# A change to a kernel

A Trainium2 kernel in raw Bass. Each change is traced through the code before it is run; then its result is given, and at the end why.

## The inputs

From the reference program:

~~~python
D_MODEL = 1024
BATCH = 1
SEQ = 512
DEPTH = 2
A_HEAD_DIM = 64
A_WIDTH = D_MODEL // 2
A_HEADS = A_WIDTH // A_HEAD_DIM
MOBA_BLOCK = 256
MOBA_TOPK = 3
MOBA_Q_CHUNK = 32
B_WIDTH = D_MODEL // 2
B_HEADS = 4
B_HEAD_DIM = B_WIDTH // B_HEADS
B_QKV_BLOCK = 4
B_CONV = 4
MLSTM_CHUNK = 64
C_WIDTH = D_MODEL
C_GROUPS = 8
C_CHUNK = 128
IN_WIDTH = 4 * A_WIDTH + 2 * B_WIDTH
MIX_WIDTH = A_WIDTH + B_WIDTH
N_EVEN = (DEPTH + 1) // 2
N_ODD = DEPTH // 2
NEG = -1e30
kernel_name = "hybrid_moba_mlstm_gmlp_block"
_drawn_inputs = setup_inputs
def setup_inputs(seed: int = 0) -> dict:
    key = jax.random.key(seed)
    ks = jax.random.split(key, 24)
    def nrm(k, shape, sc):
        return jax.random.normal(k, shape, jnp.float32) * sc
    nblk = B_WIDTH // B_QKV_BLOCK
    i_bias = nrm(ks[15], (N_EVEN, B_HEADS), 0.1)
    f_bias = jnp.linspace(3.0, 6.0, B_HEADS, dtype=jnp.float32)[None, :] + nrm(ks[16], (N_EVEN, B_HEADS), 0.1)
    return {
        "x": nrm(ks[0], (BATCH, SEQ, D_MODEL), 1.0),
        "c": nrm(ks[1], (BATCH, D_MODEL), 1.0),
        "ln_g": 1.0 + nrm(ks[2], (DEPTH, D_MODEL), 0.1),
        "ada_w": nrm(ks[3], (DEPTH, D_MODEL, 3 * D_MODEL), 0.5 * D_MODEL ** -0.5),
        "ada_b": nrm(ks[4], (DEPTH, 3 * D_MODEL), 0.02),
        "w_in": nrm(ks[5], (DEPTH, D_MODEL, IN_WIDTH), D_MODEL ** -0.5),
        "w_out": nrm(ks[6], (DEPTH, MIX_WIDTH, D_MODEL), MIX_WIDTH ** -0.5),
        "a_q_g": 1.0 + nrm(ks[7], (N_EVEN, A_HEAD_DIM), 0.1),
        "a_k_g": 1.0 + nrm(ks[8], (N_EVEN, A_HEAD_DIM), 0.1),
        "b_conv_w": nrm(ks[9], (N_EVEN, B_CONV, B_WIDTH), B_CONV ** -0.5),
        "b_conv_b": nrm(ks[10], (N_EVEN, B_WIDTH), 0.02),
        "b_wq": nrm(ks[11], (N_EVEN, nblk, B_QKV_BLOCK, B_QKV_BLOCK), B_QKV_BLOCK ** -0.5),
        "b_wk": nrm(ks[12], (N_EVEN, nblk, B_QKV_BLOCK, B_QKV_BLOCK), B_QKV_BLOCK ** -0.5),
        "b_wv": nrm(ks[13], (N_EVEN, nblk, B_QKV_BLOCK, B_QKV_BLOCK), B_QKV_BLOCK ** -0.5),
        "b_w_gates": nrm(ks[14], (N_EVEN, 3 * B_WIDTH, 2 * B_HEADS), (3 * B_WIDTH) ** -0.5),
        "b_b_gates": jnp.concatenate([i_bias, f_bias], axis=-1),
        "b_out_g": 1.0 + nrm(ks[17], (N_EVEN, B_WIDTH), 0.1),
        "b_skip": 1.0 + nrm(ks[18], (N_EVEN, B_WIDTH), 0.1),
        "c_ln_g": 1.0 + nrm(ks[19], (N_ODD, C_WIDTH), 0.1),
        "c_ln_b": nrm(ks[20], (N_ODD, C_WIDTH), 0.02),
        "c_ws": nrm(ks[21], (N_ODD, C_GROUPS, C_CHUNK, C_CHUNK), C_CHUNK ** -0.5),
        "c_bs": 1.0 + nrm(ks[22], (N_ODD, C_GROUPS, C_CHUNK), 0.1),
    }
def setup_inputs(seed=0):
    import zlib
    import numpy as np
    out = dict(_drawn_inputs(seed))
    spreads = {}
    factors = {'a_q_g': 8.0,
     'a_k_g': 8.0,
     'b_conv_b': 8.0,
     'b_out_g': 3.857,
     'b_skip': 6.013,
     'c_ln_g': 5.084,
     'c_ln_b': 39.653,
     'c_bs': 3.663}
    for name, (base, spread) in spreads.items():
        noise = np.random.default_rng([zlib.crc32(name.encode()), seed]).standard_normal(out[name].shape)
        drawn = base * np.exp(spread * noise) if base else spread * noise
        out[name] = jnp.asarray(drawn.astype(out[name].dtype))
    for name, factor in factors.items():
        out[name] = (out[name] * factor).astype(out[name].dtype)
    return out
~~~

## The kernel

This version passes the check below. Parts that the changes do not touch are left out, as marked.

~~~python
from contextlib import ExitStack
import concourse.bass as bass
from concourse import mybir
F32 = mybir.dt.float32
F32R = mybir.dt.float32r
BF16 = mybir.dt.bfloat16
ALU = mybir.AluOpType
ACT = mybir.ActivationFunctionType
AX_X = mybir.AxisListType.X
P = 128
D = 1024
T = 512
KT = D // P
NT = T // P
CH = 512
KH = 4
AH = 8
DA = 64
MH = 4
VP = 130
# ... lines 21 to 26 stand in the diff
    ("in", 0, 5, (0, 1), "feature", "bz"), ("in", 0, 0, (0, 1), "token", "aq"),
    ("in", 0, 1, (0, 1), "token", "ak"), ("in", 0, 2, (0, 1), "token", "av"),
# ... lines 29 to 34 left out
HALVES = [(c, kh) for c in range(len(CHUNKS)) for kh in CHUNKS[c][3]]
NHALF = len(HALVES)
ADA_FIRST = [(0, 2), (0, 3), (0, 0), (0, 1)]
ADA_LATER = [(0, 4), (0, 5), (1, 2), (1, 3), (1, 0), (1, 1), (1, 4), (1, 5)]
# ... lines 39 to 55 stand in the diff
ROWS = {}
for _name, _rows in (("ada_b", 48), ("ln_g", 16), ("conv_w", 16), ("conv_b", 4), ("out_g", 4),
                     ("skip", 4), ("c_ln_g", 8), ("q_g", 1), ("k_g", 1)):
    ROWS[_name] = (sum(r for _, r in ROWS.values()), _rows)
NROWS = sum(r for _, r in ROWS.values())
# ... lines 61 to 75 left out
def build(nc, x, c, ln_g, ada_w, ada_b, w_in, w_out, a_q_g, a_k_g, b_conv_w, b_conv_b, b_wq, b_wk, b_wv,
          b_w_gates, b_b_gates, b_out_g, b_skip, c_ln_g, c_ln_b, c_ws, c_bs, out):
    with ExitStack() as ctx:
        def sb(name, shape, dt=F32):
            return ctx.enter_context(nc.sbuf_tensor(name, shape, dt))
        def sem(name):
            return ctx.enter_context(nc.semaphore(name))
        acc = [ctx.enter_context(nc.psum_tensor(f"acc{g}", [P, 512], F32)) for g in range(4)]
        work = [ctx.enter_context(nc.psum_tensor(f"work{g}", [P, 512], F32)) for g in range(4)]
        raw = sb("raw", [P, RAW, KH, CH])
        w_hi = sb("w_hi", [P, SPLIT, KH, CH], F32R)
        w_lo = sb("w_lo", [P, SPLIT, KH, CH], F32R)
# ... lines 88 to 98 left out
        gate_bc = sb("gate_bc", [P, D])
        ada_row = sb("ada_row", [P, 2, CH])
        ident = sb("ident", [P, P])
# ... lines 102 to 108 left out
        c_pad = sb("c_pad", [P, KT, 32])
        mod = sb("mod", [P, 2, 16])
        gain = sb("gain", [P, 2, 8])
        bg_bc = sb("bg_bc", [P, 8])
        wm = sb("wm", [P, 8, P])
        sg_add = sb("sg_add", [P, 8, P])
# ... lines 115 to 136 left out
        ws_raw = num[:, 0:8, 0:P]
        lnb_bc = vals[:, 0:1024]
        bs_bc = gate_bc[:, :].rearrange("p (g t) -> p g t", g=8)
# ... lines 140 to 143 left out
        rows = probs[:, 2, 0:P]
        c_row = conv[0:KT, 0, 0:P]
        block_diag = wts[:, 512:640].rearrange("p (b o) -> p b o", o=4)
        wqkv = wts[:, 640:688].rearrange("p (m h o) -> p m h o", m=3, h=4)
        wg_pad = num[:, :, :].rearrange("p a b -> p (a b)")[:, 1040:1424].rearrange("p (b r) -> p b r", r=32)
        tmp = conv
        OFF = [0, 512, 896, 1152]
        def col(name, n, k=1):
# ... lines 152 to 158 stand in the diff
        rows_in, x_in, small_in, ws_in, wg_in = (sem("rows_in"), [sem(f"x_in{t}") for t in range(NT)],
# ... lines 160 to 165 stand in the diff
        var_ready = sem("var_ready")
        xt_psum, xt_evac = sem("xt_psum"), sem("xt_evac")
        wm_psum, wm_evac, sg_psum0, sg_ready = sem("wm_psum"), sem("wm_evac"), sem("sg_psum0"), sem("sg_ready")
        ada_evac, modc_psum, mod_ready = sem("ada_evac"), sem("modc_psum"), sem("mod_ready")
        gate_b_in, gate_psum, gate_ready = sem("gate_b_in"), sem("gate_psum"), sem("gate_ready")
# ... lines 171 to 194 left out
        y_exact, y_hi, y_ready = sem("y_exact"), sem("y_hi"), sem("y_ready")
# ... lines 196 to 210 left out
        def landed(eng, item):
            n = PLACE[item]
            eng.wait_ge(raw_in[n % RAW], 16 * (n // RAW + 1))
            return n % RAW
# ... lines 215 to 219 left out
        DVE_CHUNKS = [n for n, ch in enumerate(CHUNKS) if ch[5] in ("y0", "y1")]
        def acc_free(eng, chunk, g):
            before = sum(n < chunk for n in DVE_CHUNKS)
            if chunk in DVE_CHUNKS:
                eng.wait_ge(acc_freed_dve, 4 * before + g + 1)
            else:
                eng.wait_ge(acc_freed_act, 4 * (chunk - before) + g + 1)
# ... lines 227 to 230 left out
        def _(sp):
            for t in range(NT):
                sp.dma_start(xres[:, t, :], x_view[:, t, :]).then_inc(x_in[t], 16)
            for n, (kind, m) in enumerate(STREAM):
                if n >= RAW:
                    before = STREAM[n - RAW]
# ... lines 237 to 243 stand in the diff
                else:
                    chunk, kh = HALVES[m]
                    mat, layer, cc = CHUNKS[chunk][:3]
                    src = w_views[mat][layer][:, KH * kh:KH * kh + KH, CH * cc:CH * cc + CH]
                    if m == 15:
                        sp.wait_ge(s_psum, NU)
                        for t in range(NT):
                            sp.dma_start(xres[:, t, :], x_view[:, t, :]).then_inc(x_in[t], 16)
                sp.dma_start(raw[:, n % RAW, :, :], src).then_inc(raw_in[n % RAW], 16)
            for cc in range(2):
                for t in range(NT):
                    sp.wait_ge(out_ready, 4 * cc + t + 1)
                    sp.dma_start(out_view[:, t, CH * cc:CH * cc + CH],
                                 xres[:, t, CH * cc:CH * cc + CH]).then_inc(stored, 16)
            sp.wait_ge(stored, 16 * 8)
        @block.gpsimd
        def _(pool):
            count = [0]
            def link(ins):
                count[0] += 1
                ins.then_inc(pool_step, 1)
                pool.wait_ge(pool_step, count[0])
            link(pool.memset(ident[:], 0.0))
            pool.affine_select(out=ident[:], in_=ident[:], compare_op=ALU.not_equal, fill=1.0, base=0,
# ... lines 268 to 282 stand in the diff
            link(pool.memset(causal_bf[:], 0.0))
            pool.affine_select(out=causal_bf[:], in_=causal_bf[:], compare_op=ALU.is_ge, fill=NEG, base=0,
                               pattern=[[-1, P]], channel_multiplier=1).then_inc(consts, 1)
# ... lines 286 to 291 stand in the diff
            link(pool.memset(block_diag, 1.0))
# ... lines 293 to 296 left out
            pool.wait_ge(small_in, 16 * 6)
            for m in (2, 0, 1):
# ... lines 299 to 302 left out
                last.then_inc(pool_prep, 1)
            for h in range(MH):
                last = pool.memset(bx[:, h, 0:3], 0.0)
            last.then_inc(pool_prep, 1)
            link(pool.memset(head_sel[:], 0.0))
            pool.affine_select(out=head_sel[:], in_=head_sel[:], compare_op=ALU.not_equal, fill=1.0, base=0,
                               pattern=[[-1, MH], [0, P]], channel_multiplier=1).then_inc(pool_prep, 1)
# ... lines 310 to 312 left out
                                        base=-32 * g, pattern=[[-1, 8]], channel_multiplier=1))
# ... lines 314 to 329 stand in the diff
                    blk = wts[:, OFF[s]:OFF[s] + P]
# ... lines 331 to 334 left out
            for e in range(2):
# ... lines 336 to 343 stand in the diff
                chunk, kh = HALVES[w]
                layout, name = CHUNKS[chunk][4:6]
                first = kh == CHUNKS[chunk][3][0]
                if first and chunk:
                    acc_free(pe, chunk - 1, g)
# ... lines 349 to 354 stand in the diff
                        pe.wait_ge(y_ready, (k - KH if kh else k + KH) + 1)
                    if name == "cv" and chunk == 8 and i == 0 and kh == 0:
# ... lines 357 to 359 left out
                    parts = [(w_hi, act_hi), (w_hi, act_lo), (w_lo, act_hi)]
                    if layout == "token":
                        parts = [(w_hi, act_hi), (w_lo, act_hi), (w_hi, act_lo)]
                    for n, (wp, ap) in enumerate(parts):
# ... lines 364 to 373 left out
            def ada_pair(n, bank):
                for kh in range(2):
                    s = landed(pe, ("ada", 2 * n + kh))
                    for j in range(4):
                        last = pe.matmul(bank[32 * j:32 * j + 32, :], c_pad[:, KH * kh + j, :], raw[:, s, j, :],
                                         start=kh == 0, stop=kh == 1, tile_position=(0, 32 * j))
                        if j == 3 and kh == 0:
# ... lines 381 to 398 stand in the diff
                    n = 2 * t + hf
                    if n >= 4:
                        pe.wait_ge(xt_evac, n - 3)
                    for q in range(4):
# ... lines 403 to 430 stand in the diff
                pe.wait_ge(sg_ready, 2)
                for h in range(4):
                    last = pe.transpose(work[0][:, P * h:P * h + P], wbd[:, 2, h, :], ident[:, :])
                last.then_inc(wvt_psum, 1)
            def gate_eff():
                pe.wait_ge(wvt_ready, 1)
                pe.wait_ge(wg_in, 16)
                for h in range(4):
                    last = pe.matmul(work[1][:, 8 * h:8 * h + 8], wvt[:, h, :], wg_pad[:, 8 + h, 0:8],
# ... lines 440 to 451 left out
            def m_qk(n):
                pe.wait_ge(mv_evac, 4)
                pe.wait_ge(xc_ready, n % 4 + 1)
                pe.wait_ge(pool_prep, 4)
# ... lines 456 to 514 left out
                        last.then_inc(pv_psum, 1)
# ... lines 516 to 522 stand in the diff
                    last = pe.transpose(work[3][:, P * t:P * t + P], num[:, 4 * t + h, 0:P], ident[:, :])
# ... lines 524 to 560 left out
            def a_values(p):
# ... lines 562 to 566 left out
                else:
                    pe.wait_ge(y_exact, 4 + p)
# ... lines 569 to 587 left out
            def h1_transposes(t):
# ... lines 589 to 591 left out
                for k in range(KT):
                    last = pe.transpose(work[k // 4][:, P * (k % 4):P * (k % 4) + P], xn[:, t % 2, P * k:P * k + P],
                                        ident[:, :])
                last.then_inc(h1_psum, 1)
            def spatial(g):
# ... lines 597 to 599 left out
                for t in range(NT):
# ... lines 601 to 607 stand in the diff
                at((2, t), lambda t=t: m_values(t))
# ... lines 609 to 623 left out
            for slot, us in ATT_SLOTS.items():
                for u in us:
                    at(slot, lambda u=u: attention(u))
            for t, slot in enumerate(((15, 2), (15, 3), (16, 0), (16, 1))):
                at(slot, lambda t=t: h1_transposes(t))
# ... lines 629 to 652 stand in the diff
                        job()
        @block.scalar
        def _(act_e):
            count = [0]
            def link(ins):
                count[0] += 1
                ins.then_inc(act_step, 1)
                act_e.wait_ge(act_step, count[0])
            def copy(dst, src):
                return nc.scalar.activation(dst, src, ACT.Copy)
            def rsqrt(y, v, ready, n, done):
                act_e.wait_ge(ready, n)
                link(nc.scalar.activation(y, v, ACT.Ln))
                nc.scalar.activation(y, y, ACT.Exp, scale=-0.5).then_inc(done, 1)
            def split_hi(w):
# ... lines 668 to 690 stand in the diff
            for t in range(NT):
                act_e.wait_ge(x_in[t], 16)
                nc.scalar.activation(act[:, 2 * t:2 * t + 2, :].rearrange("p a b -> p (a b)"), xres[:, t, :], ACT.Square,
# ... lines 694 to 712 stand in the diff
            todo = {}
            def at(slot, job):
# ... lines 715 to 720 stand in the diff
            def gate_act(w, g, k):
                acc_wait(w, g)
                nc.scalar.activation(act[:, k, :], acc[g][:, :], ACT.Silu).then_inc(acc_freed_act, 1)
            def mv_out(t):
                act_e.wait_ge(mv_psum, t + 1)
                if t == 0:
                    act_e.wait_ge(pool_prep, 7)
                copy(mvals[:, t, :, 0:P], work[t % 3][:, :].rearrange("p (h v) -> p h v", h=MH)).then_inc(mv_evac, 1)
            def xc_out(h):
                act_e.wait_ge(conv_step, 12 + h + 1)
                nc.scalar.activation(xc[:, h, :], conv[:, h, :], ACT.Silu).then_inc(xc_ready, 1)
            def mqk_out(n):
                act_e.wait_ge(mqk_psum, n + 1)
                copy((mq if n < 4 else mk)[:, n % 4, :], work[n % 3][:, :]).then_inc(mqk_evac, 1)
            def gates_out():
                act_e.wait_ge(g_psum, 1)
                copy(gates_t[:, :], work[0][:, :]).then_inc(g_evac, 1)
            def gates_log():
                nc.scalar.preload_act_table_set(LNEXP)
                act_e.wait_ge(gt_abs, 1)
                link(nc.scalar.activation(gt[:, 3, :], gt[:, 2, :], ACT.Exp, scale=-1.0))
                nc.scalar.activation(gt[:, 3, :], gt[:, 3, :], ACT.Ln, bias=1.0).then_inc(gt_ln, 1)
            def guard():
                act_e.wait_ge(mc_ready, 1)
                nc.scalar.activation(gt[:, 9, :], gt[:, 7, :], ACT.Exp).then_inc(guard_ready, 1)
            def m_exps(h):
                act_e.wait_ge(mb_psum, h + 1)
# ... lines 748 to 751 left out
            def num_out(h):
                for a in range(2):
                    act_e.wait_ge(pv_psum, 2 * h + a + 1)
                    dst = num[:, :, :].rearrange("p (t h) v -> p t h v", t=NT)[:, 2 * a:2 * a + 2, h, 0:P + 1]
                    src = work[1 + a][:, :].rearrange("p (t v) -> p t v", t=2)[:, :, 0:P + 1]
                    copy(dst, src).then_inc(num_evac, 1)
# ... lines 758 to 767 left out
            def qt_out(p):
                act_e.wait_ge(qt_psum, p + 1)
                for e in range(2):
                    r = slice(64 * e, 64 * e + 64)
                    last = nc.scalar.activation(qt[r, 2 * p + e, :], work[p % 2][r, :], ACT.Copy,
                                                scale=col("q_g", 0)[r])
                last.then_inc(qt_ready, 1)
            def attention(u):
                if u < NU:
# ... lines 777 to 782 left out
                    nc.scalar.activation(probs[:, u % 3, 0:n], work[u % 2][:, 0:n], ACT.Exp, bias=mx[:, 1, u:u + 1],
                                         scale=qs[:, 4, q:q + 1], accum_out=rs[:, 0, u:u + 1]).then_inc(exp_ready, 1)
# ... lines 785 to 792 left out
            def y_hi_part(n):
                k = Y_ORDER[n]
                half_done(act_e, 11)
                act_e.wait_ge(y_exact, n + 1)
                copy(act_hi[:, k, :], act[:, k, :]).then_inc(y_hi, 1)
            def x1_square(t):
                act_e.wait_ge(x1_ready, t + 1)
# ... lines 800 to 802 left out
            def h1_hi_part(t):
                act_e.wait_ge(h1_exact, KT * (t + 1))
                copy(act_hi[:, :, P * t:P * t + P], act[:, :, P * t:P * t + P]).then_inc(h1_hi, 1)
            def gelu_v(w, g):
                cc = (w - 17) // 2
# ... lines 808 to 818 left out
            def silu_z(w, g):
                n = g + 4 * ((w - 25) // 2)
                acc_wait(w, g)
                if n >= 4:
                    act_e.wait_ge(z1_exact, n - 3)
                nc.scalar.activation(tmp[:, n % 4, :], acc[g][:, :], ACT.Silu).then_inc(acc_freed_act, 1)
            def z1_hi_part(k):
# ... lines 826 to 831 stand in the diff
                at((3, g), lambda g=g: gate_act(3, g, g))
# ... lines 833 to 871 left out
            at((16, 1), lambda: h1_hi_part(3))
# ... lines 873 to 880 stand in the diff
                if w == 12:
                    for job in todo.get((w, -1), []):
                        job()
                if w + 1 < NHALF:
                    split_hi(w + 1)
# ... lines 886 to 889 left out
        def _(dve):
            v_e = nc.vector
            count = [0]
            def link(ins):
                count[0] += 1
                ins.then_inc(dve_step, 1)
                dve.wait_ge(dve_step, count[0])
            def refine(y, v, t):
                link(v_e.tensor_tensor(t, y, y, ALU.mult))
                link(v_e.tensor_tensor(t, t, v, ALU.mult))
                link(v_e.tensor_scalar(t, t, -0.5, 1.5, ALU.mult, ALU.add))
                link(v_e.tensor_tensor(y, y, t, ALU.mult))
# ... lines 902 to 910 stand in the diff
                dst = mod[:, layer, 4 * cc:4 * cc + 4]
                ins = v_e.tensor_tensor(dst, work[2 + n % 2 if n < 4 else 3][:, 0:4], col("ada_b", 24 * layer + 4 * cc, 4), ALU.add)
                if cc >= 2:
                    link(ins)
                    ins = v_e.scalar_tensor_tensor(out=gain[:, layer, 4 * cc - 8:4 * cc - 4], in0=dst, scalar=1.0,
                                                   in1=col("ln_g", 8 * layer + 4 * cc - 8, 4), op0=ALU.add,
                                                   op1=ALU.mult)
                ins.then_inc(mod_ready, 1)
# ... lines 919 to 925 stand in the diff
            refine(rms[:, 2, 0:4], rms[:, 1, 0:4], rms[:, 3, 0:4])
            for t in range(NT):
                v_e.tensor_scalar(xres[:, t, :], xres[:, t, :], rms[:, 2, t:t + 1], None, ALU.mult).then_inc(xn_ready, 1)
            dve.wait_ge(rows_t, 1)
# ... lines 930 to 942 stand in the diff
            dve.wait_ge(xt_evac, 8)
            def h_part(k):
                v_e.tensor_scalar(act[:, k, :], act[:, k, :], gain[:, 0, k:k + 1], mod[:, 0, k:k + 1], ALU.mult,
                                  ALU.add).then_inc(h_exact, 1)
            def h_lo_part(k):
                dve.wait_ge(h_hi, k + 1)
                minus(act_lo[:, k, :], act[:, k, :], act_hi[:, k, :]).then_inc(h_ready, 1)
# ... lines 950 to 956 left out
            def at(slot, job):
                todo.setdefault(slot, []).append(job)
# ... lines 959 to 964 stand in the diff
                                work[1][:, 0:32].rearrange("p (h r) -> p h r", h=4)).then_inc(eff_ready, 1)
            def conv_tap(j, h):
                w = col("conv_w", 4 * j + h)
                if j == 0:
                    dve.wait_ge(acc_freed_act, h + 1)
                    dve.wait_ge(pool_prep, 5)
                    ins = v_e.tensor_scalar(conv[:, h, :], bx[:, h, 0:T], w, col("conv_b", h), ALU.mult, ALU.add)
                else:
                    dve.wait_ge(conv_step, 4 * (j - 1) + h + 1)
                    ins = v_e.scalar_tensor_tensor(out=conv[:, h, :], in0=bx[:, h, j:j + T], scalar=w,
                                                   in1=conv[:, h, :], op0=ALU.mult, op1=ALU.add)
                ins.then_inc(conv_step, 1)
# ... lines 977 to 979 left out
                    last = v_e.tensor_scalar(xc[:, h, :], xc[:, h, :], col("skip", h), None, ALU.mult)
                last.then_inc(skip_done, 1)
            def gates_add():
                dve.wait_ge(gt_psum, 1)
                for m in range(2):
                    ins = v_e.tensor_tensor(
# ... lines 986 to 991 left out
            def log_forget():
# ... lines 993 to 998 left out
                v_e.tensor_tensor(pre[:, 3, :], pre[:, 2, :], gt[:, 4, 8:12], ALU.add).then_inc(lf_ready, 1)
# ... lines 1000 to 1029 left out
            def head_stats(h):
                dve.wait_ge(num_evac, 2 * h + 2)
                for t in range(NT):
                    ins = v_e.bn_stats(st6[:, 4 * t + h, :], num[:, 4 * t + h, 0:P])
                link(ins)
                for t in range(NT):
                    ins = v_e.bn_aggr(mv2[:, 4 * t + h, :], st6[:, 4 * t + h, :])
# ... lines 1037 to 1070 left out
                v_e.tensor_scalar(kt[:, p, :], work[p % 2][:, :], col("k_g", 0), None, ALU.mult).then_inc(kt_ready, 1)
# ... lines 1072 to 1075 left out
                v_e.scalar_tensor_tensor(out=xc[:, h, :], in0=work[3][:, :], scalar=col("out_g", h), in1=xc[:, h, :],
                                         op0=ALU.mult, op1=ALU.add).then_inc(yb_part, 1)
# ... lines 1078 to 1113 left out
            def residual(w, g, done):
                cc = CHUNKS[HALVES[w][0]][2]
# ... lines 1116 to 1121 left out
                ins = v_e.tensor_tensor(xres[:, g, CH * cc:CH * cc + CH], xres[:, g, CH * cc:CH * cc + CH],
# ... lines 1123 to 1135 left out
            def h1_part(t):
                dve.wait_ge(h1_psum, t + 1)
                dve.wait_ge(mod_ready, 8)
                for k in range(KT):
                    v_e.tensor_scalar(act[:, k, P * t:P * t + P], work[k // 4][:, P * (k % 4):P * (k % 4) + P],
                                      gain[:, 1, k:k + 1], mod[:, 1, k:k + 1], ALU.mult, ALU.add).then_inc(h1_exact, 1)
            def h1_lo_part(t):
                dve.wait_ge(h1_hi, t + 1)
                cs = slice(P * t, P * t + P)
                minus(act_lo[:, :, cs], act[:, :, cs], act_hi[:, :, cs]).then_inc(h1_ready, 1)
            def cv_stats(w, g):
                cc = (w - 17) // 2
                dve.wait_ge(acc_freed_act, 24 + 4 * cc + g + 1)
                ins = v_e.bn_stats(st6[:, 2 * g + cc, :], vg[:, g, CH * cc:CH * cc + CH])
                if cc:
                    link(ins)
                    ins = v_e.bn_aggr(mv2[:, g, :], st6[:, 2 * g:2 * g + 2, :].rearrange("p a b -> p (a b)"))
                    link(ins)
            def cv_norm():
                v_e.tensor_scalar(rms[:, 1, 0:4], mv2[:, 0:4, 1], 1e-5, None, ALU.add).then_inc(cvar_ready, 1)
# ... lines 1156 to 1160 left out
            def spatial_out(g):
                dve.wait_ge(sg_psum, g + 1)
                t3 = probs[:, g % 3, :].rearrange("p (t q) -> p t q", t=NT)
                link(v_e.scalar_tensor_tensor(out=t3, in0=work[g % 3][:, :].rearrange("p (t q) -> p t q", t=NT),
                                              scalar=col("c_ln_g", g),
                                              in1=sg_add[:, g:g + 1, :].to_broadcast((P, NT, P)), op0=ALU.mult,
                                              op1=ALU.add))
# ... lines 1168 to 1171 left out
                dve.wait_ge(us_ready, n + 1)
                v_e.tensor_tensor(act[:, n, :], act[:, n, :], tmp[:, n % 4, :], ALU.mult).then_inc(z1_exact, 1)
# ... lines 1174 to 1181 stand in the diff
                at((9, g), lambda g=g: square_sums(4 + g))
# ... lines 1183 to 1259 left out
~~~

## The check

Each version is built for the chip and then run in the instruction-level simulator with its race detector on. The run must end, and the outputs must be finite and agree with the reference within bounds. A version can fail by a data race, a semaphore race, a deadlock, NaN or inf, wrong values, a read of memory that it has not written, or a refusal by the build. The simulator fills memory that was never written with NaN and refuses most reads of bytes that still belong to an earlier tile.

## Change 1, to the kernel above

~~~diff
--- before.py
+++ after.py
@@ -21,6 +21,7 @@
 NEG = -1e30
 RAW = 3
 SPLIT = 2
+PARTS = 2
 LNEXP = "natural_log_exp_and_others"
 CHUNKS = [
     ("in", 0, 4, (0, 1), "feature", "bx"), ("in", 0, 3, (0, 1), "feature", "az"),
@@ -39,17 +40,16 @@
 ADA = ADA_FIRST + ADA_LATER
 GATE_ITEMS = [n for n, (_, cc) in enumerate(ADA) if cc >= 4]
 MOD_ITEMS = [n for n, (_, cc) in enumerate(ADA) if cc < 4]
-ADA_SLOT = {n: (2 * (n - 4), 1) for n in range(4, 12)} | {10: (13, 0), 11: (14, 1)}
-ADA_USE_SLOT = {n: (s, g + 1) for n, (s, g) in ADA_SLOT.items()} | {10: (16, 2), 11: (17, 2)}
+ADA_LANDS = {4: 1, 5: 2, 6: 4, 7: 5, 8: 10, 9: 11, 10: 14, 11: 16}
+ADA_USE_SLOT = {4: (2, 3), 5: (4, 2), 6: (5, 3), 7: (6, 3), 8: (10, 3), 9: (13, 0), 10: (17, 0), 11: (19, 0)}
 def plan_stream():
     stream = [("ada", n) for n in range(2 * len(ADA_FIRST))]
     stream.insert(4, ("w", 0))
-    ada = 2 * len(ADA_FIRST)
     for w in range(1, NHALF):
         stream.append(("w", w))
-        if w % 2 == 1 and ada < 2 * len(ADA):
-            stream += [("ada", ada), ("ada", ada + 1)]
-            ada += 2
+        for n, after in ADA_LANDS.items():
+            if after == w:
+                stream += [("ada", 2 * n), ("ada", 2 * n + 1)]
     return stream
 STREAM = plan_stream()
 PLACE = {item: n for n, item in enumerate(STREAM)}
@@ -152,7 +152,7 @@
             r = ROWS[name][0] + n
             return cols[:, r:r + k]
         raw_in = [sem(f"raw_in{s}") for s in range(RAW)]
-        ada_used = sem("ada_used")
+        ada_mult, ada_used = sem("ada_mult"), sem("ada_used")
         w_hi_ready, w_lo_ready = sem("w_hi_ready"), sem("w_lo_ready")
         even_half_done, acc_ready = sem("even_half_done"), sem("acc_ready")
         acc_freed_act, acc_freed_dve = sem("acc_freed_act"), sem("acc_freed_dve")
@@ -160,6 +160,7 @@
                                                  sem("small_in"), sem("ws_in"), sem("wg_in"))
         consts, pool_step, dve_step, act_step = sem("consts"), sem("pool_step"), sem("dve_step"), sem("act_step")
         wg_zero, pool_prep = sem("wg_zero"), sem("pool_prep")
+        rows_in_pool = sem("rows_in_pool")
         rows_t, cols_ready = sem("rows_t"), sem("cols_ready")
         c_in, c_psum, c_ready = sem("c_in"), sem("c_psum"), sem("c_ready")
         ss_ready, ln_ready, xn_ready = sem("ss_ready"), sem("ln_ready"), sem("xn_ready")
@@ -237,7 +238,7 @@
                     if before[0] == "ada":
                         sp.wait_ge(ada_used, before[1] + 1)
                     else:
-                        sp.wait_ge(w_lo_ready, before[1] + 1)
+                        sp.wait_ge(w_lo_ready, PARTS * (before[1] + 1))
                 if kind == "ada":
                     layer, cc = ADA[m // 2]
                     src = ada_views[layer][:, KH * (m % 2):KH * (m % 2) + KH, CH * cc:CH * cc + CH]
@@ -268,15 +269,14 @@
                                pattern=[[-1, P]], channel_multiplier=1).then_inc(consts, 1)
             link(pool.memset(c_pad[:], 0.0))
             pool.memset(ones[:], 1.0).then_inc(consts, 1)
-            link(pool.memset(wg_pad, 0.0))
-            pool.dma_start(wg_pad[:, :, 0:8], b_w_gates[0].rearrange("(b p) r -> p b r", p=P)).then_inc(wg_in, 16)
-            pool.dma_start(ws_raw, c_ws[0].rearrange("g t s -> t g s")).then_inc(ws_in, 16)
-            pool.dma_start(lnb_bc, c_ln_b[0:1, :].to_broadcast((P, D))).then_inc(small_in, 16)
-            pool.dma_start(gate_bc[:, :], c_bs[0:1].rearrange("a g t -> a (g t)").to_broadcast((P, D))).then_inc(small_in, 16)
-            pool.dma_start(bg_bc[:, :], b_b_gates[0:1, :].to_broadcast((P, 8))).then_inc(small_in, 16)
-            for m, w in enumerate((b_wq, b_wk, b_wv)):
-                pool.dma_start(wqkv[:, m, :, :],
-                               w[0].rearrange("(h b) i o -> (b i) h o", h=4)).then_inc(small_in, 16)
+            for name, a in (("conv_w", b_conv_w[0]), ("conv_b", b_conv_b), ("out_g", b_out_g), ("skip", b_skip),
+                            ("c_ln_g", c_ln_g)):
+                r, n = ROWS[name]
+                pool.dma_start(rows[r:r + n, :], a.rearrange("l (j f) -> (l j) f", f=P)).then_inc(rows_in_pool, 16)
+            for name, a in (("q_g", a_q_g), ("k_g", a_k_g)):
+                r = ROWS[name][0]
+                for e in range(2):
+                    pool.dma_start(rows[r:r + 1, DA * e:DA * e + DA], a).then_inc(rows_in_pool, 16)
             link(pool.memset(ident_bf[:], 0.0))
             pool.affine_select(out=ident_bf[:], in_=ident_bf[:], compare_op=ALU.not_equal, fill=1.0, base=0,
                                pattern=[[-1, P]], channel_multiplier=1).then_inc(consts, 1)
@@ -286,6 +286,16 @@
             link(pool.memset(upper[:], 1.0))
             pool.affine_select(out=upper[:], in_=upper[:], compare_op=ALU.is_ge, fill=0.0, base=0,
                                pattern=[[1, P]], channel_multiplier=-1).then_inc(consts, 1)
+            link(pool.memset(wg_pad, 0.0))
+            landed(pool, ("ada", 2 * len(ADA_FIRST) - 2))
+            pool.dma_start(wg_pad[:, :, 0:8], b_w_gates[0].rearrange("(b p) r -> p b r", p=P)).then_inc(wg_in, 16)
+            pool.dma_start(ws_raw, c_ws[0].rearrange("g t s -> t g s")).then_inc(ws_in, 16)
+            pool.dma_start(lnb_bc, c_ln_b[0:1, :].to_broadcast((P, D))).then_inc(small_in, 16)
+            pool.dma_start(gate_bc[:, :], c_bs[0:1].rearrange("a g t -> a (g t)").to_broadcast((P, D))).then_inc(small_in, 16)
+            pool.dma_start(bg_bc[:, :], b_b_gates[0:1, :].to_broadcast((P, 8))).then_inc(small_in, 16)
+            for m, w in enumerate((b_wq, b_wk, b_wv)):
+                pool.dma_start(wqkv[:, m, :, :],
+                               w[0].rearrange("(h b) i o -> (b i) h o", h=4)).then_inc(small_in, 16)
             pool.wait_ge(ws_in, 16)
             pool.affine_select(out=ws_raw, in_=ws_raw, compare_op=ALU.is_ge, fill=0.0, base=0,
                                pattern=[[0, 8], [-1, P]], channel_multiplier=1).then_inc(pool_prep, 1)
@@ -314,16 +324,36 @@
             pool.wait_ge(sg_psum0, 8)
             pool.memset(mvals[:, :, :, P:P + 1], 1.0).then_inc(pool_prep, 1)
             pool.memset(neg_m[:], 0.0).then_inc(pool_prep, 1)
-            def gate_bias(n):
-                layer, cc = ADA[n]
-                pool.wait_ge(ada_evac, n + 1)
-                if n > GATE_ITEMS[0]:
-                    pool.wait_ge(gate_b_in, 16 * GATE_ITEMS.index(n))
-                pool.dma_start(ada_row[1:2, n % 2, :], ada_b[layer:layer + 1, CH * cc:CH * cc + CH]).then_inc(gate_b_in, 16)
-            gate_bias(4)
-            gate_bias(5)
+            def gate_bias(layer):
+                pool.dma_start(gate_bc[:, :], ada_b[layer:layer + 1, 2 * D:3 * D].to_broadcast((P, D))).then_inc(gate_b_in, 16)
+            def ada_sum(n):
+                row = ada_row[:, n % 2, :]
+                if n < 6:
+                    pool.wait_ge(modc_psum, n - 1)
+                else:
+                    m = n - 2
+                    if m in GATE_ITEMS:
+                        pool.wait_ge(gate_psum, GATE_ITEMS.index(m) + 1)
+                    else:
+                        pool.wait_ge(modc_psum, MOD_ITEMS.index(m) + 1)
+                for kh in range(2):
+                    s = landed(pool, ("ada", 2 * n + kh))
+                    pool.wait_ge(ada_mult, 2 * n + kh - 7)
+                    link(pool.tensor_tensor(raw[:, s, 0:2, :], raw[:, s, 0:2, :], raw[:, s, 2:4, :], ALU.add))
+                    if kh:
+                        link(pool.tensor_tensor(row, row, raw[:, s, 0, :], ALU.add))
+                        pool.tensor_tensor(row, row, raw[:, s, 1, :], ALU.add).then_inc(ada_used, 1)
+                    else:
+                        pool.tensor_tensor(row, raw[:, s, 0, :], raw[:, s, 1, :], ALU.add).then_inc(ada_used, 1)
+                        pool.wait_ge(ada_used, 2 * n + 1)
+            pool.wait_ge(sg_ready, 2)
+            gate_bias(0)
+            ada_sum(4)
             pool.wait_ge(xc_ready, MH)
             pool.memset(run[:, :, 0:PAD], 0.0).then_inc(pool_prep, 1)
+            ada_sum(5)
+            ada_sum(6)
+            ada_sum(7)
             for h in range(MH):
                 for n, s in enumerate(S_ORDER):
                     pool.wait_ge(wt_mult, NT * h + n + 1)
@@ -336,8 +366,12 @@
                 if e:
                     pool.wait_ge(qt_zero, 1)
                 pool.memset(xres[64 - 64 * e:P - 64 * e, :, CH * e:CH * e + CH], 0.0).then_inc(qt_zero, 1)
-            gate_bias(10)
-            gate_bias(11)
+            ada_sum(8)
+            ada_sum(9)
+            pool.wait_ge(acc_freed_dve, 8)
+            gate_bias(1)
+            ada_sum(10)
+            ada_sum(11)
         @block.tensor
         def _(pe):
             def group(w, g):
@@ -349,6 +383,8 @@
                 s = w % SPLIT
                 for i in range(KH):
                     k = KH * kh + i
+                    if g == 0 and i % 2 == 0:
+                        pe.wait_ge(w_lo_ready, PARTS * w + i // 2 + 1)
                     if name in ("bx",) and g == 0:
                         pe.wait_ge(h_ready, k + 1)
                     if name == "y0" and chunk == 6 and g == 0:
@@ -381,18 +417,19 @@
                             last.then_inc(ada_used, 1)
                 last.then_inc(ada_used, 1)
             def mod_cols(n, bank):
-                pe.wait_ge(ada_evac, n + 1)
+                pe.wait_ge(*((ada_evac, n + 1) if n < 4 else (ada_used, 2 * n + 2)))
                 for q in range(4):
                     last = pe.matmul(bank[:, q:q + 1], ada_row[:, n % 2, P * q:P * q + P], ones[:, 0:1],
                                      start=True, stop=True)
                 last.then_inc(modc_psum, 1)
             def gate_row(n, bank):
-                pe.wait_ge(ada_evac, n + 1)
-                pe.wait_ge(gate_b_in, 16 * (GATE_ITEMS.index(n) + 1))
+                pe.wait_ge(*((ada_evac, n + 1) if n < 4 else (ada_used, 2 * n + 2)))
                 pe.matmul(bank[:, :], ones[:, :], ada_row[:, n % 2, :], start=True, stop=True).then_inc(gate_psum, 1)
             pe.wait_ge(consts, 2)
             pe.wait_ge(c_in, 16)
             pe.transpose(work[2][:, 0:KT], c_row, ident[0:KT, 0:KT]).then_inc(c_psum, 1)
+            pe.wait_ge(c_ready, 1)
+            ada_pair(0, work[2])
             for t in range(NT):
                 pe.wait_ge(xn_ready, t + 1)
                 for hf in range(2):
@@ -403,28 +440,28 @@
                         k = 4 * hf + q
                         last = pe.transpose(acc[n % 4][:, P * q:P * q + P], xres[:, t, P * k:P * k + P], ident[:, :])
                     last.then_inc(xt_psum, 1)
-            pe.wait_ge(rows_in, 16 * 11)
+            pe.wait_ge(rows_in, 16 * 2)
+            pe.wait_ge(rows_in_pool, 16 * 9)
             pe.transpose(work[0][:, 0:NROWS], rows[0:NROWS, :], ident[0:NROWS, 0:NROWS]).then_inc(rows_t, 1)
-            def first_mod(n):
-                if n >= 2:
-                    pe.wait_ge(mod_ready, n - 1)
-                ada_pair(n, work[2 + n % 2])
+            ada_pair(1, work[3])
+            for n in range(4):
                 mod_cols(n, work[2 + n % 2])
-            pe.wait_ge(c_ready, 1)
-            first_mod(0)
-            pe.wait_ge(pool_prep, 1)
-            pe.wait_ge(cols_ready, 1)
-            for hf in range(2):
-                for q in range(4):
-                    last = pe.transpose(work[hf][:, P * q:P * q + P], ws_raw[:, 4 * hf + q, :], ident[:, :])
-                last.then_inc(wm_psum, 1)
-            pe.wait_ge(small_in, 16 * 6)
-            for g in range(8):
-                pe.wait_ge(wm_evac, g // 4 + 1)
-                pe.matmul(work[g // 4][:, P * (g % 4):P * (g % 4) + P], lnb_bc[:, P * g:P * g + P], wm[:, g, :],
-                          start=True, stop=True).then_inc(sg_psum0, 1)
-            for n in range(1, 4):
-                first_mod(n)
+                if n + 2 < 4:
+                    pe.wait_ge(mod_ready, n + 1)
+                    ada_pair(n + 2, work[2 + n % 2])
+            def wm_transposes():
+                pe.wait_ge(pool_prep, 1)
+                pe.wait_ge(cols_ready, 1)
+                for hf in range(2):
+                    for q in range(4):
+                        last = pe.transpose(work[hf][:, P * q:P * q + P], ws_raw[:, 4 * hf + q, :], ident[:, :])
+                    last.then_inc(wm_psum, 1)
+            def ln_b_sums():
+                pe.wait_ge(small_in, 16 * 6)
+                for g in range(8):
+                    pe.wait_ge(wm_evac, g // 4 + 1)
+                    pe.matmul(work[g // 4][:, P * (g % 4):P * (g % 4) + P], lnb_bc[:, P * g:P * g + P], wm[:, g, :],
+                              start=True, stop=True).then_inc(sg_psum0, 1)
             def wv_transposes():
                 pe.wait_ge(consts, 5)
                 pe.wait_ge(pool_prep, 2)
@@ -516,7 +553,7 @@
             def hb_transposes(h):
                 if h == 0:
                     pe.wait_ge(hb_ready, 1)
-                    pe.wait_ge(mod_ready, len(MOD_ITEMS))
+                    pe.wait_ge(mod_ready, 7)
                 else:
                     pe.wait_ge(yb_part, h)
                 for t in range(NT):
@@ -601,7 +638,7 @@
                     last = pe.matmul(work[g % 3][:, P * t:P * t + P], vg[:, t, P * g:P * g + P], wm[:, g, :],
                                      start=True, stop=True)
                 last.then_inc(sg_psum, 1)
-            extra = {(0, 0): [wv_transposes], (0, 3): [gate_eff]}
+            extra = {(0, 1): [wm_transposes], (0, 2): [ln_b_sums], (1, 0): [wv_transposes], (1, 2): [gate_eff]}
             def at(slot, job):
                 extra.setdefault(slot, []).append(job)
             for t in range(NT):
@@ -629,24 +666,15 @@
             for g in range(8):
                 at((22 + g // 4, g % 4) if g < 4 else (24, g % 4), lambda g=g: spatial(g))
             bank3_free = {4: (mod_ready, 4), 5: (gate_ready, 1), 6: (gate_ready, 2), 7: (mod_ready, 5),
-                          8: (mod_ready, 6), 9: (mod_ready, 7), 10: (y_exact, 8), 11: (ada_evac, 11)}
-            def ada_later(n):
+                          8: (mod_ready, 6), 9: (y_exact, 8), 10: (mod_ready, 8), 11: (gate_ready, 3)}
+            def ada_use(n):
                 pe.wait_ge(*bank3_free[n])
-                ada_pair(n, work[3])
-            def ada_use(n):
-                if n in MOD_ITEMS:
-                    mod_cols(n, work[3])
-                else:
-                    if n >= 10:
-                        pe.wait_ge(*((ada_evac, 12) if n == 10 else (gate_ready, 3)))
-                    gate_row(n, work[3])
+                (mod_cols if n in MOD_ITEMS else gate_row)(n, work[3])
             for n in range(4, 12):
-                at(ADA_SLOT[n], lambda n=n: ada_later(n))
                 at(ADA_USE_SLOT[n], lambda n=n: ada_use(n))
             for w in range(NHALF):
                 for job in extra.get((w, -1), []):
                     job()
-                pe.wait_ge(w_lo_ready, w + 1)
                 for g in range(4):
                     group(w, g)
                     for job in extra.get((w, g), []):
@@ -668,23 +696,22 @@
                 s = landed(act_e, ("w", w))
                 if w >= SPLIT:
                     half_done(act_e, w - SPLIT)
-                copy(w_hi[:, w % SPLIT, :, :], raw[:, s, :, :]).then_inc(w_hi_ready, 1)
+                for a in range(PARTS):
+                    copy(w_hi[:, w % SPLIT, 2 * a:2 * a + 2, :], raw[:, s, 2 * a:2 * a + 2, :]).then_inc(w_hi_ready, 1)
             def ada_out(n):
                 act_e.wait_ge(ada_used, 2 * n + 2)
-                copy(ada_row[:, n % 2, :], work[2 + n % 2 if n < 4 else 3][:, :]).then_inc(ada_evac, 1)
+                copy(ada_row[:, n % 2, :], work[2 + n % 2][:, :]).then_inc(ada_evac, 1)
+            def ada_mul(n, kh):
+                s = landed(act_e, ("ada", 2 * n + kh))
+                for j in range(KH):
+                    k = KH * kh + j
+                    ins = nc.scalar.activation(raw[:, s, j, :], raw[:, s, j, :], ACT.Copy, scale=c_pad[:, k, 0:1])
+                ins.then_inc(ada_mult, 1)
             act_e.dma_start(c_row, c.rearrange("l (j f) -> (l j) f", f=P)).then_inc(c_in, 16)
             flat = [("ada_b", ada_b), ("ln_g", ln_g)]
             for name, a in flat:
                 r, n = ROWS[name]
                 act_e.dma_start(rows[r:r + n, :], a.rearrange("l (j f) -> (l j) f", f=P)).then_inc(rows_in, 16)
-            for name, a in (("conv_w", b_conv_w[0]), ("conv_b", b_conv_b), ("out_g", b_out_g), ("skip", b_skip),
-                            ("c_ln_g", c_ln_g)):
-                r, n = ROWS[name]
-                act_e.dma_start(rows[r:r + n, :], a.rearrange("l (j f) -> (l j) f", f=P)).then_inc(rows_in, 16)
-            for name, a in (("q_g", a_q_g), ("k_g", a_k_g)):
-                r = ROWS[name][0]
-                for e in range(2):
-                    act_e.dma_start(rows[r:r + 1, DA * e:DA * e + DA], a).then_inc(rows_in, 16)
             nc.scalar.preload_act_table_set("silu_and_others")
             act_e.wait_ge(c_psum, 1)
             nc.scalar.activation(c_pad[:, :, 0], work[2][:, 0:KT], ACT.Silu).then_inc(c_ready, 1)
@@ -694,19 +721,16 @@
                                      accum_out=rms[:, 0, t:t + 1]).then_inc(ss_ready, 1)
             nc.scalar.preload_act_table_set(LNEXP)
             rsqrt(rms[:, 2, 0:4], rms[:, 1, 0:4], var_ready, 1, ln_ready)
+            ada_out(0)
             for n in range(8):
                 act_e.wait_ge(xt_psum, n + 1)
                 t, hf = n // 2, n % 2
                 copy(act[:, 4 * hf:4 * hf + 4, P * t:P * t + P],
                      acc[n % 4][:, :].rearrange("p (k q) -> p k q", k=4)).then_inc(xt_evac, 1)
-            ada_out(0)
-            for hf in range(2):
-                act_e.wait_ge(wm_psum, hf + 1)
-                copy(wm[:, 4 * hf:4 * hf + 4, :], work[hf][:, :].rearrange("p (k q) -> p k q", k=4)).then_inc(wm_evac, 1)
-            for n in range(1, 4):
-                if n == 2:
-                    split_hi(0)
-                ada_out(n)
+            ada_out(1)
+            split_hi(0)
+            ada_out(2)
+            ada_out(3)
             for k in range(KT):
                 act_e.wait_ge(h_exact, k + 1)
                 copy(act_hi[:, k, :], act[:, k, :]).then_inc(h_hi, 1)
@@ -715,6 +739,11 @@
                 todo.setdefault(slot, []).append(job)
             def acc_wait(w, g):
                 act_e.wait_ge(acc_ready, 4 * (w // 2) + g + 1)
+            def wm_out():
+                for hf in range(2):
+                    act_e.wait_ge(wm_psum, hf + 1)
+                    copy(wm[:, 4 * hf:4 * hf + 4, :],
+                         work[hf][:, :].rearrange("p (k q) -> p k q", k=4)).then_inc(wm_evac, 1)
             def bx_out(g):
                 acc_wait(1, g)
                 copy(bx[:, g, 3:3 + T], acc[g][:, :]).then_inc(acc_freed_act, 1)
@@ -826,6 +855,10 @@
                 half_done(act_e, 27)
                 act_e.wait_ge(z1_exact, k + 1)
                 copy(act_hi[:, k, :], act[:, k, :]).then_inc(z1_hi, 1)
+            for n, after in ADA_LANDS.items():
+                for kh in range(2):
+                    at((after - 1, kh), lambda n=n, kh=kh: ada_mul(n, kh))
+            at((0, 1), wm_out)
             for g in range(4):
                 at((1, g), lambda g=g: bx_out(g))
                 at((2, g), lambda g=g: mv_out(g))
@@ -873,8 +906,6 @@
             at((16, 1), lambda: nc.scalar.preload_act_table_set("gelu_apprx_tanh_and_others"))
             at((20, 0), cv_rsqrt)
             at((24, 0), lambda: nc.scalar.preload_act_table_set("silu_and_others"))
-            for n in range(4, 12):
-                at(ADA_SLOT[n], lambda n=n: ada_out(n))
             for k in range(KT):
                 at((27, 3), lambda k=k: z1_hi_part(k))
             for w in range(NHALF):
@@ -902,9 +933,11 @@
             def minus(dst, whole, hi):
                 return v_e.tensor_tensor(dst, whole, hi.bitcast(F32), ALU.subtract)
             def split_lo(w):
-                dve.wait_ge(w_hi_ready, w + 1)
                 s = landed(dve, ("w", w))
-                minus(w_lo[:, w % SPLIT, :, :], raw[:, s, :, :], w_hi[:, w % SPLIT, :, :]).then_inc(w_lo_ready, 1)
+                for a in range(PARTS):
+                    dve.wait_ge(w_hi_ready, PARTS * w + a + 1)
+                    ks = slice(2 * a, 2 * a + 2)
+                    minus(w_lo[:, w % SPLIT, ks, :], raw[:, s, ks, :], w_hi[:, w % SPLIT, ks, :]).then_inc(w_lo_ready, 1)
             def mod_out(n):
                 layer, cc = ADA[n]
                 dve.wait_ge(modc_psum, MOD_ITEMS.index(n) + 1)
@@ -919,7 +952,9 @@
             def gate_out(n):
                 cc = ADA[n][1]
                 dve.wait_ge(gate_psum, GATE_ITEMS.index(n) + 1)
-                v_e.tensor_copy(gate_bc[:, CH * (cc - 4):CH * (cc - 3)], work[3][:, :]).then_inc(gate_ready, 1)
+                dve.wait_ge(gate_b_in, 16 * (ADA[n][0] + 1))
+                dst = gate_bc[:, CH * (cc - 4):CH * (cc - 3)]
+                v_e.tensor_tensor(dst, work[3][:, :], dst, ALU.add).then_inc(gate_ready, 1)
             dve.wait_ge(ss_ready, NT)
             v_e.tensor_scalar(rms[:, 1, 0:4], rms[:, 0, 0:4], 1.0 / D, 1e-6, ALU.mult, ALU.add).then_inc(var_ready, 1)
             dve.wait_ge(ln_ready, 1)
@@ -930,13 +965,8 @@
             v_e.tensor_copy(cols[:, :], work[0][:, 0:NROWS]).then_inc(cols_ready, 1)
             dve.wait_ge(cols_ready, 1)
             mod_out(0)
-            dve.wait_ge(small_in, 16 * 6)
-            for a in range(2):
-                dve.wait_ge(sg_psum0, 4 * a + 4)
-                v_e.tensor_tensor(sg_add[:, 4 * a:4 * a + 4, :], work[a][:, :].rearrange("p (g t) -> p g t", g=4),
-                                  bs_bc[:, 4 * a:4 * a + 4, :], ALU.add).then_inc(sg_ready, 1)
             for n in range(1, 4):
-                if n == 3:
+                if n == 2:
                     split_lo(0)
                 mod_out(n)
             dve.wait_ge(mod_ready, 4)
@@ -959,6 +989,12 @@
             def wvt_out():
                 dve.wait_ge(wvt_psum, 1)
                 v_e.tensor_copy(wvt, work[0][:, :].rearrange("p (h c) -> p h c", h=4)).then_inc(wvt_ready, 1)
+            def sg_out():
+                dve.wait_ge(small_in, 16 * 6)
+                for a in range(2):
+                    dve.wait_ge(sg_psum0, 4 * a + 4)
+                    v_e.tensor_tensor(sg_add[:, 4 * a:4 * a + 4, :], work[a][:, :].rearrange("p (g t) -> p g t", g=4),
+                                      bs_bc[:, 4 * a:4 * a + 4, :], ALU.add).then_inc(sg_ready, 1)
             def eff_out():
                 dve.wait_ge(eff_psum, 1)
                 v_e.tensor_copy(wg_pad[:, 8:12, 0:8],
@@ -1174,8 +1210,9 @@
             def z1_lo_part(k):
                 dve.wait_ge(z1_hi, k + 1)
                 minus(act_lo[:, k, :], act[:, k, :], act_hi[:, k, :]).then_inc(z1_ready, 1)
-            at((0, 0), wvt_out)
-            at((0, 3), eff_out)
+            at((0, 2), sg_out)
+            at((1, 0), wvt_out)
+            at((1, 2), eff_out)
             for g in range(4):
                 at((1, g), lambda g=g: conv_tap(0, g))
                 at((7, g), lambda g=g: square_sums(g))
~~~

### Trace

1. Hunks in order.
 - `PARTS`, `ADA_LANDS`, `ADA_USE_SLOT`, `plan_stream`: a new order of loads into the three `raw` slots.
 - Semaphores `ada_mult` and `rows_in_pool` are added; SP now waits `w_lo_ready` at `PARTS * (before[1] + 1)`.
 - Pool: row DMAs move here from ACT; the weight DMAs move behind `landed(pool, ("ada", 6))`; `gate_bias` fills `gate_bc`; `ada_sum` writes `raw` and `ada_row`.
 - PE: `ada_pair(0)` and `ada_pair(1)` move earlier; wm, ln_b, wv and eff jobs become slot jobs; `bank3_free` and the `mod_ready` threshold in `hb_transposes` change; `w_lo_ready` is waited in halves.
 - ACT: split `split_hi`, `ada_mul` in place on `raw`, `wm_out` as a job.
 - DVE: split `split_lo`, `gate_out` adds the bias in `gate_bc`, `sg_out` as a job.

2. Row loads. Does anything reach the transpose unwritten? Pool issues conv_w, conv_b, out_g, skip, c_ln_g (5) plus q_g and k_g in two halves each (4), which is 9; PE waits `16 * 9`. ACT keeps ada_b and ln_g; PE waits `16 * 2`. Rows are 48+16+16+4+4+4+8+1+1 = 102, all covered. Only full totals are waited for, as the Trainium skill's DMA page requires.

3. Start-up banks. `ada_pair(0, work[2])` follows `c_ready`, so the Silu read of `work[2]` is finished. `ada_out(0)` precedes the xt copies on ACT and needs only `ada_used` 2, which PE gives before the xt transposes. `mod_cols(0)` waits `ada_evac` 1; `ada_pair(2)` waits `mod_ready` 1; `ada_pair(3)` waits 2. These close.

4. Is `ada_used` a semaphore race, now that both PE and Pool raise it? PE raises it to 8 through `ada_pair(3)`. Pool's first raise is in `ada_sum(4)`, after `modc_psum` 3; `mod_cols(2)` stands after `ada_pair(3)` on PE, and matmuls complete in order per the Trainium skill's TensorE page. ACT's `ada_mul` also comes after `ada_out(3)`, which waits for 8. Ordered.

5. Is the new ada arithmetic right? `ada_mul` scales raw row j per partition by `c_pad[:, k, 0:1]`; Pool adds pairs 0+2 and 1+3, then both into `row`, with `link` between dependent steps. The ones-matmul then sums all 128 partitions. Every operand is in SBUF, legal for Pool. `gate_bc` takes `ada_b` columns 2048 to 3071 after `sg_ready` 2, so `bs_bc` has been read; `gate_out` waits `gate_b_in` 16 or 32.

6. Stream positions, by hand: ada0-3 at 0-3, w0 4, ada4-7 5-8, w1 9, ada8,9 10-11, w2 12, ada10,11 13-14, w3 15, w4 16, ada12,13 17-18, w5 19, ada14,15 20-21, w6-w10 22-26, ada16,17 27-28, w11 29, ada18,19 30-31, w12-w14 32-34, ada20,21 35-36, w15 37, w16 38, ada22 39, ada23 40, w17 41.

7. First trip: w0 sits in slot 1 and ada6 (7) follows it, needing `w_lo_ready` 2. `split_hi(0)` follows `ada_out(1)`, and `split_lo(0)` follows `mod_out(1)`; neither needs ada6. Closed.

8. Middle trip: w4 (16, slot 1) needs ada10 used, which is `ada_sum(5)`, behind Pool's `xc_ready` wait for 4. ACT's `split_hi(4)` opens w=3. This closes only if the `xc_out` jobs stand at ACT slots below w=3; that placement is left out and stays undecided.

9. Late trip: w16 (38) uses slot 38 % 3 = 2, whose previous item is 35 = ada20. SP runs `sp.wait_ge(ada_used, 21)`. The 21st raise is `ada_sum(10)`, kh 0, and on Pool it stands after `pool.wait_ge(acc_freed_dve, 8)` and `gate_bias(1)`. What gives 8? By `acc_free`, only y0/y1 chunks count there, 4 each; ACT frees chunks 0-5 (24, as `cv_stats` uses), the y0 chunks are 6 and 7, and cv starts at chunk 8 (w 16, 17). So 8 needs the residual of chunk 7 for g = 3, after PE group (15, 3).

10. Can group (15, 3) and its residual run before w16 lands? The ACT loop prints `if w + 1 < NHALF: split_hi(w + 1)` ahead of the slot jobs, so iteration w=15 opens with `split_hi(16)`, which calls `landed(act_e, ("w", 16))`. ACT stops there, and ACT's slot (15, g) jobs are behind it.

11. PE runs groups (15, 0) to (15, 2), then the job at (15, 2), `h1_transposes(0)`, before group (15, 3). That job reads `xn` of token tile 0, the normalised x1, whose square is ACT's `x1_square(0)`, waiting on `x1_ready` 1. That in turn needs chunk 7's sum from group (15, 0). The slot of `x1_square` is left out; a job consuming w=15 output belongs at w=15, behind `split_hi(16)`. DVE's loop is left out too; should `split_lo(16)` open w=15 as ACT's split does, the residuals themselves are stuck as well.

12. The cycle: SP's w16 load waits for Pool's ada20; Pool waits for the eighth `acc_freed_dve`; that needs group (15, 3); PE is held at (15, 2) by the norm; ACT is held by w16. Could prefetch depth help? No: slot 2 is the only slot w16 may use, and SP issues in order. The old stream placed every ada item by w=15 with PE doing the use at (13, 0) and (14, 1), without a wait on w=15's residual.

13. Remaining places: `ada_sum(8)` and `ada_sum(9)` wait `modc_psum` 5 and 6, raised at PE (5, 3) and (6, 3). `ada_use(9)` at (13, 0) waits `y_exact` 8, the wait formerly at that slot. `hb_transposes` now needs `mod_ready` 7, from slot (10, 3); the order against its own slot is left out.

14. Weighing: counts, values and bank handovers close. The wait at `acc_freed_dve` 8, sitting before the release of the slot that w16 needs, forms a loop in which every printed link holds, with the slot of `x1_square` or `split_lo` among those unseen. The forecast is a run that stops near w=15.

Verdict before the run: it deadlocks (chance of passing: 14 in 100).

### Result

The version deadlocked.

~~~text
DeadlockException: Deadlock detected!
simulate(): machine quiescent with 40 timeline(s) still parked — deadlock:
  core 0 I-135: parked on SemWait { wait: SyncWait { sync_type: semaphore, id: 104, ant_name: Some("ada_used"), wait_mode: sem_ge_imm, wait_value: Some(21), wait_reg: None }, receive_overhead_ns: 0 }
  core 0 I-1963: parked on SemWait { wait: SyncWait { sync_type: semaphore, id: 216, ant_name: Some("xn1_ready"), wait_mode: sem_ge_imm, wait_value: Some(1), wait_reg: None }, receive_overhead_ns: 29 }
~~~

## Trying a fix

Steps 9 to 12 found this. `ada_used` 21 is SP's wait to reuse ada20's slot for w16; `xn1_ready` 1 is likely PE's, in `h1_transposes(0)`. Pool's `acc_freed_dve` 8 wait precedes `ada_sum(10)`, though only `gate_bias(1)` needs it. Two of 40 parked timelines are shown.

~~~diff
--- before.py
+++ after.py
@@ -369,8 +369,8 @@
             ada_sum(8)
             ada_sum(9)
+            ada_sum(10)
+            ada_sum(11)
             pool.wait_ge(acc_freed_dve, 8)
             gate_bias(1)
-            ada_sum(10)
-            ada_sum(11)
         @block.tensor
         def _(pe):
~~~

`ada_sum(10)` now needs only `modc_psum` 7 and `ada_mult` 13 and 14, due by w=13, so w16 can load. `ada_sum(11)` needs `modc_psum` 8 and the products at (15, 0) and (15, 1), which w16 opens. `gate_bias(1)` still follows all eight residual reads of `gate_bc`, and `gate_out` still waits for it. No total changes. Left-out slots in the later half, never reached by the failing run, may hide another fault. Chance of passing: 77 in 100.

The patched version passed the check.

The run confirms that w16 loads once `ada_sum(10)` stands above the wait, and that the later slots finish; the patched version was not run on a chip. The patch cures the fault. `ada_sum(10)` also waits in `landed` for ada20 and ada21; `ada_mult` 13 and 14 imply both landings, since ACT's `ada_mul` waits for them first.

## Why change 1 failed

The deciding rule comes from the code: SP issues its loads in order, and `n % RAW` gives each item one slot, so no wait ahead of the increment that frees a slot may need the item that refills it or an item that SP issues later. Before the change PE's `ada_pair` raised every `ada_used`, for items 0 to 3 at start-up and for the rest at `ADA_SLOT`, ahead of w=15, and no increment on Pool freed a slot. A chip would likely hang too (not run); the Trainium skill's hang page names unsatisfiable semaphore waits as a cause.

The trace in hindsight. The forecast was right, and steps 9 to 12 decided it. Step 12's phrase "PE doing the use at (13, 0) and (14, 1)" holds for `raw`: those were `ADA_SLOT`, where `ada_pair` consumed `raw`; the old `ada_use` jobs stood at (16, 2) and (17, 2). Step 1 has a false phrase: the wv and eff jobs do not become slot jobs, since they stood in `extra` at (0, 0) and (0, 3) already and only move to (1, 0) and (1, 2). The forecast does not rest on it.

Step 11 rested on left-out slots for `x1_square` and a guess about `split_lo`; the parked wait supports the norm link, and the guess about `split_lo` stays open. Step 8's doubt about `xc_out` is settled: the failing run stopped at the w16 load, beyond w4. Step 13 left the order of `hb_transposes` open; the patched version passed with its new threshold.

To carry over. When a load order or a producer's place on an in-order queue changes, find the increment that frees each reused slot and check that no wait ahead of it on its engine needs, directly or through other engines, the item that will refill that slot or an item issued after it by the same loader.
